# Rescheduling of the second layer norm's transposes, modulation and high/low split against the first up-projection matmuls

A Trainium2 kernel in Tile, reviewed for correctness before it was run.

## The reference

~~~python
import jax, jax.numpy as jnp
from jax import lax
import numpy as np
D_MODEL = 2048
BATCH = 1
SEQ = 256
DEPTH = 1
NSA_HEADS = 8
NSA_GROUPS = 2
NSA_HPG = NSA_HEADS // NSA_GROUPS
NSA_HD = 128
CMP_LEN = 32
CMP_STRIDE = 16
CMP_HID = 256
SLC_LEN = 64
SLC_TOPK = 16
WINDOW = 512
Q_BLOCK = 128
ML_HEADS = 4
ML_DQK = 128
ML_DV = 256
ML_CHUNK = 64
ML_CONV = 4
D_FF = 5632
FFN_CONV = 3
ALPHA = (2 * DEPTH) ** 0.25
BETA = (8 * DEPTH) ** -0.25
LN_EPS = 1e-5
NEG_INF = -1e30
IN_SIZES = (NSA_HEADS * NSA_HD, 3 * 2 * NSA_GROUPS * NSA_HD, 3 * NSA_HEADS,
            2 * ML_HEADS * ML_DQK, ML_HEADS * ML_DV, 2 * ML_HEADS, ML_HEADS * ML_DV, 2 * D_MODEL)
IN_COLS = (NSA_HEADS * NSA_HD + 3 * 2 * NSA_GROUPS * NSA_HD + 3 * NSA_HEADS
           + 2 * ML_HEADS * ML_DQK + ML_HEADS * ML_DV + 2 * ML_HEADS + ML_HEADS * ML_DV + 2 * D_MODEL)
kernel_name = "nsa_mlstm_convffn_hybrid"
def layer_norm(x, gain=None, bias=None):
    xf = x.astype(jnp.float32)
    mu = jnp.mean(xf, axis=-1, keepdims=True)
    var = jnp.mean(jnp.square(xf - mu), axis=-1, keepdims=True)
    y = (xf - mu) * lax.rsqrt(var + LN_EPS)
    if gain is not None:
        y = y * gain.astype(jnp.float32) + bias.astype(jnp.float32)
    return y.astype(x.dtype)
def masked_softmax(s, mask):
    p = jax.nn.softmax(jnp.where(mask, s, NEG_INF), axis=-1)
    return jnp.where(mask, p, 0.0)
def causal_dwconv(x, w, b):
    k, ch = w.shape
    y = lax.conv_general_dilated(x, w[:, None, :].astype(x.dtype), window_strides=(1,),
                                 padding=[(k - 1, 0)], dimension_numbers=('NWC', 'WIO', 'NWC'),
                                 feature_group_count=ch)
    return y + b.astype(x.dtype)
def compress_blocks(k, pe, w1, w2):
    b, s, g, hd = k.shape
    n_ch = s // CMP_STRIDE
    r = CMP_LEN // CMP_STRIDE
    ch = k.reshape(b, n_ch, CMP_STRIDE, g, hd)
    blocks = jnp.concatenate([ch[:, j:n_ch - r + 1 + j] for j in range(r)], axis=2)
    blocks = blocks + pe[None, None, :, None, :].astype(k.dtype)
    flat = blocks.transpose(0, 1, 3, 2, 4).reshape(b, n_ch - r + 1, g, CMP_LEN * hd)
    return jax.nn.gelu(flat @ w1) @ w2
def nsa_attention(q, kv, gate_raw, cmp_pe, cmp_w1, cmp_w2):
    b, s, _ = q.shape
    q = q.reshape(b, s, NSA_GROUPS, NSA_HPG, NSA_HD)
    kv = kv.reshape(b, s, 3, 2, NSA_GROUPS, NSA_HD)
    gates = jax.nn.sigmoid(gate_raw).reshape(b, s, NSA_GROUPS, NSA_HPG, 3)
    scale = NSA_HD ** -0.5
    kc = compress_blocks(kv[:, :, 0, 0], cmp_pe[0], cmp_w1[0], cmp_w2[0])
    vc = compress_blocks(kv[:, :, 0, 1], cmp_pe[1], cmp_w1[1], cmp_w2[1])
    n_cmp = kc.shape[1]
    n_slc = s // SLC_LEN
    ks = kv[:, :, 1, 0].reshape(b, n_slc, SLC_LEN, NSA_GROUPS, NSA_HD).transpose(0, 3, 1, 2, 4)
    vs = kv[:, :, 1, 1].reshape(b, n_slc, SLC_LEN, NSA_GROUPS, NSA_HD).transpose(0, 3, 1, 2, 4)
    pad = ((0, 0), (WINDOW, 0), (0, 0), (0, 0))
    kw = jnp.pad(kv[:, :, 2, 0], pad)
    vw = jnp.pad(kv[:, :, 2, 1], pad)
    c_start = jnp.arange(n_cmp) * CMP_STRIDE
    s_start = jnp.arange(n_slc) * SLC_LEN
    overlap = ((c_start[:, None] < s_start[None, :] + SLC_LEN)
               & (c_start[:, None] + CMP_LEN > s_start[None, :])).astype(jnp.float32)
    n_sel = min(SLC_TOPK, n_slc)
    n_blk = s // Q_BLOCK
    q_blocks = q.reshape(b, n_blk, Q_BLOCK, NSA_GROUPS, NSA_HPG, NSA_HD).swapaxes(0, 1)
    g_blocks = gates.reshape(b, n_blk, Q_BLOCK, NSA_GROUPS, NSA_HPG, 3).swapaxes(0, 1)
    bidx = jnp.arange(b)[:, None, None, None]
    gidx = jnp.arange(NSA_GROUPS)[None, :, None, None]
    slc_ids = jnp.arange(n_slc)
    def block(args):
        blk, qb, gb = args
        t = blk * Q_BLOCK + jnp.arange(Q_BLOCK)
        s_c = jnp.einsum('bqghd,bngd->bghqn', qb, kc, preferred_element_type=jnp.float32) * scale
        mask_c = (c_start + CMP_LEN - 1)[None, :] <= t[:, None]
        p_c = masked_softmax(s_c, mask_c)
        o_c = jnp.einsum('bghqn,bngd->bqghd', p_c, vc)
        imp = jnp.sum(p_c, axis=2) @ overlap
        cur = t // SLC_LEN
        forced = (slc_ids[None, :] == 0) | (slc_ids[None, :] == cur[:, None]) | (slc_ids[None, :] == cur[:, None] - 1)
        valid = s_start[None, :] <= t[:, None]
        score = jnp.where(forced, 1e6, jnp.where(valid, imp, -1.0))
        idx = lax.top_k(score, n_sel)[1]
        k_sel = ks[bidx, gidx, idx]
        v_sel = vs[bidx, gidx, idx].reshape(b, NSA_GROUPS, Q_BLOCK, n_sel * SLC_LEN, NSA_HD)
        s_s = jnp.einsum('bqghd,bgqnld->bghqnl', qb, k_sel, preferred_element_type=jnp.float32) * scale
        s_s = s_s.reshape(b, NSA_GROUPS, NSA_HPG, Q_BLOCK, n_sel * SLC_LEN)
        pos = idx[..., None] * SLC_LEN + jnp.arange(SLC_LEN)
        mask_s = (pos <= t[None, None, :, None, None]).reshape(b, NSA_GROUPS, 1, Q_BLOCK, n_sel * SLC_LEN)
        p_s = masked_softmax(s_s, mask_s)
        o_s = jnp.einsum('bghqm,bgqmd->bqghd', p_s, v_sel)
        kwb = lax.dynamic_slice_in_dim(kw, blk * Q_BLOCK, WINDOW + Q_BLOCK, axis=1)
        vwb = lax.dynamic_slice_in_dim(vw, blk * Q_BLOCK, WINDOW + Q_BLOCK, axis=1)
        kpos = blk * Q_BLOCK - WINDOW + jnp.arange(WINDOW + Q_BLOCK)
        mask_w = (kpos[None, :] <= t[:, None]) & (kpos[None, :] > t[:, None] - WINDOW) & (kpos[None, :] >= 0)
        s_w = jnp.einsum('bqghd,bkgd->bghqk', qb, kwb, preferred_element_type=jnp.float32) * scale
        p_w = masked_softmax(s_w, mask_w)
        o_w = jnp.einsum('bghqk,bkgd->bqghd', p_w, vwb)
        gbf = gb.astype(jnp.float32)
        return gbf[..., 0:1] * o_c + gbf[..., 1:2] * o_s + gbf[..., 2:3] * o_w
    out = lax.map(block, (jnp.arange(n_blk), q_blocks, g_blocks))
    return out.swapaxes(0, 1).reshape(b, s, NSA_HEADS * NSA_HD).astype(q.dtype)
def mlstm(qk, v, if_raw, o_raw, conv_w, conv_b, gate_b, norm_g):
    b, s, _ = qk.shape
    qk = jax.nn.silu(causal_dwconv(qk, conv_w, conv_b))
    q, k = jnp.split(qk, 2, axis=-1)
    gi = (if_raw + gate_b).astype(jnp.float32)
    i_pre = gi[..., :ML_HEADS]
    log_f = jax.nn.log_sigmoid(gi[..., ML_HEADS:])
    nc = s // ML_CHUNK
    def chunks(a, d):
        return a.reshape(b, nc, ML_CHUNK, ML_HEADS, d).transpose(1, 0, 3, 2, 4).astype(jnp.float32)
    def gchunks(a):
        return a.reshape(b, nc, ML_CHUNK, ML_HEADS).transpose(1, 0, 3, 2)
    qc = chunks(q, ML_DQK)
    kc = chunks(k, ML_DQK) * (ML_DQK ** -0.5)
    vc = chunks(v, ML_DV)
    causal = jnp.tril(jnp.ones((ML_CHUNK, ML_CHUNK), dtype=bool))
    def body(carry, xs):
        c_st, n_st, m_st = carry
        qt, kt, vt, ig, lf = xs
        bcum = jnp.cumsum(lf, axis=-1)
        dmat = jnp.where(causal, bcum[..., :, None] - bcum[..., None, :] + ig[..., None, :], NEG_INF)
        inter = bcum + m_st[..., None]
        m_t = jnp.maximum(inter, jnp.max(dmat, axis=-1))
        w_inter = jnp.exp(inter - m_t)
        smat = jnp.einsum('bhtd,bhsd->bhts', qt, kt) * jnp.exp(dmat - m_t[..., None])
        num = w_inter[..., None] * jnp.einsum('bhtd,bhvd->bhtv', qt, c_st) + jnp.einsum('bhts,bhsv->bhtv', smat, vt)
        den = w_inter * jnp.einsum('bhtd,bhd->bht', qt, n_st) + jnp.sum(smat, axis=-1)
        h = num / jnp.maximum(jnp.abs(den), jnp.exp(-m_t))[..., None]
        b_last = bcum[..., -1]
        a = b_last[..., None] - bcum + ig
        m_new = jnp.maximum(b_last + m_st, jnp.max(a, axis=-1))
        decay = jnp.exp(b_last + m_st - m_new)
        wa = jnp.exp(a - m_new[..., None])
        c_new = decay[..., None, None] * c_st + jnp.einsum('bhs,bhsv,bhsd->bhvd', wa, vt, kt)
        n_new = decay[..., None] * n_st + jnp.einsum('bhs,bhsd->bhd', wa, kt)
        return (c_new, n_new, m_new), h
    init = (jnp.zeros((b, ML_HEADS, ML_DV, ML_DQK), jnp.float32),
            jnp.zeros((b, ML_HEADS, ML_DQK), jnp.float32),
            jnp.zeros((b, ML_HEADS), jnp.float32))
    _, h = lax.scan(body, init, (qc, kc, vc, gchunks(i_pre), gchunks(log_f)))
    h = h.transpose(1, 0, 3, 2, 4).reshape(b, s, ML_HEADS, ML_DV)
    mu = jnp.mean(h, axis=-1, keepdims=True)
    var = jnp.mean(jnp.square(h - mu), axis=-1, keepdims=True)
    h = ((h - mu) * lax.rsqrt(var + LN_EPS)).reshape(b, s, ML_HEADS * ML_DV) * norm_g.astype(jnp.float32)
    return (h * jax.nn.sigmoid(o_raw.astype(jnp.float32))).astype(qk.dtype)
def token_mixer(h, w_in, cmp_pe, cmp_w1, cmp_w2, ml_conv_w, ml_conv_b, ml_gate_b, ml_norm_g,
                w_br_nsa, w_br_ml, w_o):
    proj = h @ w_in
    offs = np.cumsum(IN_SIZES)[:-1].tolist()
    nsa_q, nsa_kv, nsa_g, ml_qk, ml_v, ml_if, ml_o, merge_g = jnp.split(proj, offs, axis=-1)
    y_nsa = nsa_attention(nsa_q, nsa_kv, nsa_g, cmp_pe, cmp_w1, cmp_w2)
    y_ml = mlstm(ml_qk, ml_v, ml_if, ml_o, ml_conv_w, ml_conv_b, ml_gate_b, ml_norm_g)
    g_nsa, g_ml = jnp.split(jax.nn.sigmoid(merge_g), 2, axis=-1)
    merged = g_nsa * (y_nsa @ w_br_nsa) + g_ml * (y_ml @ w_br_ml)
    return merged @ w_o
def conv_ffn(h, w_up, conv_w, conv_b, w_down):
    a, g = jnp.split(h @ w_up, 2, axis=-1)
    a = causal_dwconv(a, conv_w, conv_b)
    return (jax.nn.silu(a) * g) @ w_down
def setup_inputs(seed: int = 0) -> dict:
    key = jax.random.key(seed)
    ks = jax.random.split(key, 24)
    def nrm(k, shape, scale):
        return jax.random.normal(k, shape, jnp.float32) * scale
    d = D_MODEL
    ml_qk_w = 2 * ML_HEADS * ML_DQK
    f_bias = jnp.linspace(3.0, 6.0, ML_HEADS)[None, :] + nrm(ks[9], (DEPTH, ML_HEADS), 0.1)
    i_bias = nrm(ks[10], (DEPTH, ML_HEADS), 0.1)
    return {
        "x": nrm(ks[0], (BATCH, SEQ, d), 1.0),
        "c": nrm(ks[1], (BATCH, d), 1.0),
        "w_ada": nrm(ks[2], (DEPTH, d, 6 * d), d ** -0.5),
        "b_ada": nrm(ks[3], (DEPTH, 6 * d), 0.01),
        "w_in": nrm(ks[4], (DEPTH, d, IN_COLS), d ** -0.5),
        "cmp_pe": nrm(ks[5], (DEPTH, 2, CMP_LEN, NSA_HD), 0.02),
        "cmp_w1": nrm(ks[6], (DEPTH, 2, CMP_LEN * NSA_HD, CMP_HID), (CMP_LEN * NSA_HD) ** -0.5),
        "cmp_w2": nrm(ks[7], (DEPTH, 2, CMP_HID, NSA_HD), CMP_HID ** -0.5),
        "ml_conv_w": nrm(ks[8], (DEPTH, ML_CONV, ml_qk_w), ML_CONV ** -0.5),
        "ml_conv_b": nrm(ks[11], (DEPTH, ml_qk_w), 0.01),
        "ml_gate_b": jnp.concatenate([i_bias, f_bias], axis=-1),
        "ml_norm_g": 1.0 + nrm(ks[12], (DEPTH, ML_HEADS * ML_DV), 0.02),
        "w_br_nsa": nrm(ks[13], (DEPTH, NSA_HEADS * NSA_HD, d), (NSA_HEADS * NSA_HD) ** -0.5),
        "w_br_ml": nrm(ks[14], (DEPTH, ML_HEADS * ML_DV, d), (ML_HEADS * ML_DV) ** -0.5),
        "w_o": nrm(ks[15], (DEPTH, d, d), BETA * d ** -0.5),
        "w_up": nrm(ks[16], (DEPTH, d, 2 * D_FF), d ** -0.5),
        "ffn_conv_w": nrm(ks[17], (DEPTH, FFN_CONV, D_FF), FFN_CONV ** -0.5),
        "ffn_conv_b": nrm(ks[18], (DEPTH, D_FF), 0.01),
        "w_down": nrm(ks[19], (DEPTH, D_FF, d), BETA * D_FF ** -0.5),
        "ln_g": 1.0 + nrm(ks[20], (DEPTH, 2, d), 0.02),
        "ln_b": nrm(ks[21], (DEPTH, 2, d), 0.01),
    }
def reference(x, c, w_ada, b_ada, w_in, cmp_pe, cmp_w1, cmp_w2, ml_conv_w, ml_conv_b, ml_gate_b,
              ml_norm_g, w_br_nsa, w_br_ml, w_o, w_up, ffn_conv_w, ffn_conv_b, w_down, ln_g, ln_b):
    c_act = jax.nn.silu(c)
    for l in range(DEPTH):
        mod = (c_act @ w_ada[l] + b_ada[l])[:, None, :]
        sh1, sc1, g1, sh2, sc2, g2 = jnp.split(mod, 6, axis=-1)
        h = layer_norm(x) * (1.0 + sc1) + sh1
        y = token_mixer(h, w_in[l], cmp_pe[l], cmp_w1[l], cmp_w2[l], ml_conv_w[l], ml_conv_b[l],
                        ml_gate_b[l], ml_norm_g[l], w_br_nsa[l], w_br_ml[l], w_o[l])
        x = layer_norm(ALPHA * x + g1 * y, ln_g[l, 0], ln_b[l, 0])
        h = layer_norm(x) * (1.0 + sc2) + sh2
        y = conv_ffn(h, w_up[l], ffn_conv_w[l], ffn_conv_b[l], w_down[l])
        x = layer_norm(ALPHA * x + g2 * y, ln_g[l, 1], ln_b[l, 1])
    return x
_drawn_inputs = setup_inputs
def setup_inputs(seed=0):
    import zlib
    import numpy as np
    out = dict(_drawn_inputs(seed))
    spreads = {}
    factors = {'b_ada': 6.782,
     'cmp_pe': 198.59,
     'ml_conv_b': 23.334,
     'ml_norm_g': 92.963,
     'ffn_conv_b': 22.893,
     'ln_b': 3.865}
    for name, (base, spread) in spreads.items():
        noise = np.random.default_rng([zlib.crc32(name.encode()), seed]).standard_normal(out[name].shape)
        drawn = base * np.exp(spread * noise) if base else spread * noise
        out[name] = __import__('jax').numpy.asarray(drawn.astype(out[name].dtype))
    for name, factor in factors.items():
        out[name] = (out[name] * factor).astype(out[name].dtype)
    return out
~~~

## The kernel before

This version passed the check below.

Parts that the change does not touch are left out, as marked.

~~~python
from contextlib import ExitStack
import concourse.bass as bass
import concourse.tile as tile
from concourse import mybir
from concourse._compat import with_exitstack
F32 = mybir.dt.float32
F32R = mybir.dt.float32r
AF = mybir.ActivationFunctionType
ALU = mybir.AluOpType
AX = mybir.AxisListType
PSUM = bass.MemoryType.PSUM
P = 128
S = 256
D = 2048
KD = D // P
H, G, HPG, HD = 8, 2, 4, 128
NCMP = 15
CMP_LEN, CMP_STRIDE = 32, 16
MH, MDV = 4, 256
DFF = 5632
KF = DFF // P
ALPHA = 2 ** 0.25
EPS = 1e-5
NEG = -1e30
SCALE = HD ** -0.5
NBLK = 24
NDOWN = 3 * 11 + 2 * 6
NEV = 100
GROUPS = (3, 4, 5, 4)
GR1 = 1.0
UR = 0.5
NT2 = 8
RATES = (1.0, 0.7, 0.55)
WB = (7, 4, 4)
NU0, NU1 = 4, 1
WARM = 20
OFFB, OFFA, OFFN = 16, 48, 64
PLACE = (16, 48)
MORD = (0, 2, 1, 3)
PTV = 2
YA = 2
ACOLS = 2596
AW = 392
A_MO, A_G, A_IF, A_V, A_MV = 0, 1024, 1048, 1056, 1568
C_ID, C_U, C_CADD, C_C01, C_SEL, C_ONE, C_N = 0, 128, 256, 288, 320, 352, 360
(R_C, R_BADA, R_CW, R_CB, R_PE, R_NG, R_N) = (0, 16, 112, 144, 152, 216, 224)
R_FB, R_FN = 3 * KF, 4 * KF
@with_exitstack
def build(ctx: ExitStack, tc: tile.TileContext, d, out, dbg=None):
# ... lines 50 to 54 left out
    p0 = ctx.enter_context(tc.tile_pool(name="p0", bufs=1))
    wp = ctx.enter_context(tc.tile_pool(name="wp", bufs=1))
    psm = ctx.enter_context(tc.tile_pool(name="psm", bufs=4, space=PSUM))
    psa = ctx.enter_context(tc.tile_pool(name="psa", bufs=4, space=PSUM))
    cst = p0.tile([P, C_N], F32, name="cst")
    prm = p0.tile([P, R_N], F32, name="prm")
    nc.sync.dma_start(prm, d["prm"])
    nc.sync.dma_start(cst, d["cst"])
    epsc = p0.tile([P, 1], F32, name="epsc")
    nc.vector.memset(epsc, EPS)
    modc = p0.tile([P, 6, KD], F32, name="modc")
    parts = p0.tile([P, 2, KD, 2], F32, name="parts")
    st0 = p0.tile([P, 4, 6], F32, name="st_0", tag="st", bufs=2)
    msk = p0.tile([P, P], F32, name="msk", tag="t2", bufs=NT2)
    xt = p0.tile([P, 2, D], F32, name="xt", tag="t16")
# ... lines 70 to 77 left out
    qsel = cst[:, C_SEL:C_SEL + 1]
    def mm(o, lhsT, rhs, start, stop):
        nc.tensor.matmul(o, lhsT, rhs, start=start, stop=stop)
    def t2(shape, name, dt=F32):
        return p0.tile(shape, dt, name=name, tag="t2", bufs=NT2)
    def bank(pool, name, dt=F32):
        return pool.tile([P, 512], dt, name=name, tag="b")
    def load(src):
        n = src.shape[-1]
        t = wp.tile([P, 1024], F32, name="w", tag="w", bufs=WB[0])
# ... lines 88 to 90 left out
    def behind(ins, other):
        tc.add_manual_dep(ins.ins, other.ins.name, mybir.DependencyInfo(
            mybir.DependencyClass.NoSync, mybir.DependencyReason.DATA), reason="order")
    def load_split(src, off=0, offl=None):
        n = src.shape[-1]
        t = load(src)
        wh = wp.tile([P, 1024 + OFFN], F32R, name="wh", tag="wh", bufs=WB[1])[:, off:off + 1024]
        wl = wp.tile([P, 1024 + OFFN], F32R, name="wl", tag="wl", bufs=WB[2])
# ... lines 99 to 116 left out
    def rstd_steps(var, out_ap, n, nm):
        t = p0.tile([P, 3, 8], F32, name="rs_" + nm, tag="rs", bufs=4)
# ... lines 119 to 141 left out
    crow = p0.tile([P, D], F32, name="crow")
# ... lines 143 to 158 left out
    def ada_cols(m, n, k0, k1, then=None):
# ... lines 160 to 171 left out
        yield last
    def ada_rows(m, dst, c):
        yield from ada_cols(m, 1, 8 * c, 8 * c + 8)
        for _ in range(YA):
# ... lines 176 to 188 left out
    class Ticker:
        def __init__(self):
            self.q, self.credit, self.late = [], 0.0, []
        def add(self, g, front=False):
            self.q.insert(min(1, len(self.q)) if front else len(self.q), g)
        def flush(self):
# ... lines 195 to 216 left out
    pg = gst.enter_context(tc.tile_pool(name="pg", bufs=1))
    def big(name, offset=0):
        t = p0.tile([P, 2 * KD * S + OFFN], F32R, name=name, tag="hT")[:, offset:offset + 2 * KD * S]
        return t.rearrange("p (k a b) -> p k a b", k=KD, a=2)
    hT = big("hT")
    nT = pg.tile([P, KD, S], F32, name="nT", tag="u16")
    def ln_stats(src, nm):
        st = p0.tile([P, 4, 6], F32, name="st_" + nm, tag="st", bufs=2)
# ... lines 225 to 229 left out
    def ln_start(st, nm):
        mv = p0.tile([P, 3], F32, name="mv_" + nm, tag="mv", bufs=4)
# ... lines 232 to 234 left out
        return mv, steps
    def ln_aggr(st, nm):
        mv, steps = ln_start(st, nm)
        for _ in steps:
# ... lines 239 to 278 left out
    gates0 = pg.tile([P, OFFN + 2 * NU0 * 512], F32, name="gates0", tag="gates0")[:, OFFN:]
    gates0 = gates0.rearrange("p (u t n) -> p u t n", u=NU0, t=2)
    ast = ExitStack()
    pa = ast.enter_context(tc.tile_pool(name="pa", bufs=1))
    identr = pa.tile([P, P], F32R, name="identr")
    maskr = pa.tile([P, P], F32R, name="maskr")
    nc.vector.tensor_copy(identr, ident)
    nc.vector.tensor_copy(maskr, msk)
    accC = pa.tile([P, 4, S], F32, name="accC", tag="c4")
    KT = pa.tile([P, G, 2, 2, P], F32, name="KT")
    accQ = pa.tile([P, H, S], F32, name="accQ")
    MV1 = MDV + 1
    accM = pa.tile([P, 8, S], F32, name="accM", tag="m8")
    projA = pa.tile([P, 2, ACOLS], F32, name="projA")
# ... lines 293 to 305 left out
    kcT = pa.tile([P, 2, 16], F32, name="kcT")
    vcm = pa.tile([16, 2, P], F32, name="vcm")
    def compress():
# ... lines 309 to 311 left out
        for kv in range(2):
            xe = pa.tile([P, 32, 2, 16], F32, name="xe", tag="xe")
# ... lines 314 to 334 left out
            gt = pa.tile([P, 2, 32], F32, name="gT%d" % kv)
# ... lines 336 to 360 left out
    gsig = pa.tile([P, 2, 24], F32, name="gsig")
    gview = gsig.rearrange("p t (h b) -> p t h b", b=3)
    so = projA[:, :, A_MO:A_MO + 1024]
    gb = pa.tile([P, 8], F32, name="gb")
    nc.sync.dma_start(gb, d["ml_gate_b"][0:1, :].to_broadcast([P, 8]))
    gif = pa.tile([P, 2, 8], F32, name="gif")
    sm = pa.tile([P, 8, 2, 4], F32, name="sm")
    lf, mn, fc, uc, mc, em, den, rr = [sm[:, i] for i in range(8)]
    sc8 = pa.tile([P, 3, 16], F32, name="sc8")
# ... lines 370 to 434 left out
    for gi, kn in enumerate(GROUPS):
# ... lines 436 to 466 left out
        for c in range(6):
            pss = [bank(psm, "ps_a%d" % t) for t in range(2)]
            aw = AW if c < 4 else 512
            for k in range(k0, k0 + kn):
                wh, wl = next(wa if c < 4 else wv)
                for t in range(2):
                    mm_a(pss[t][:, :aw], hT, k, t, wh, wl, k == k0, k == k0 + kn - 1)
                if not nxt and c in (3, 4) and (k - k0) % 2:
                    next(steps)
            for t in range(2):
                dst, src = projA[:, t, c * AW:(c + 1) * AW], pss[t][:, :aw]
                if c >= 4:
                    dst = mv1[:, t, 2 * c - 8:2 * c - 6, :MDV]
                    src = src.rearrange("p (h v) -> p h v", v=MDV)
                if gi == 0:
                    nc.scalar.copy(dst, src)
                else:
                    nc.vector.tensor_add(dst, src, dst)
            if not nxt:
                if c == 2:
                    while comp:
                        work()
                    misc = pa.tile([P, 4, S], F32, name="misc", tag="c4")
                    steps = gate_steps(misc)
                    next(steps)
        k0 += kn
        if nxt:
# ... lines 494 to 498 left out
    def rows_gen(w, i0, tiles, xT, nm):
        pss = [bank(psm, "ps_%s%d" % (nm, t)) for t in range(2)]
        for i in range(tiles):
            wh, wl = load_split(w[i0 + i])
# ... lines 503 to 515 left out
    def fill_gen():
        for u in range(NU0 + NU1):
# ... lines 518 to 520 left out
            if u < NU0:
                for t in range(2):
                    nc.scalar.copy(gates0[:, u, t, :], pss[t])
            else:
                held[u] = pss
    filler = fill_gen()
    def fill(n):
        for _ in range(n):
            if next(filler, 1) is None:
                tk.tick(RATES[0])
    y_nsaT = pg.tile([P, H, 2, S], F32R, name="y_nsaT", tag="u16")
    y_mlT = p0.tile([P, 8, 2, S], F32R, name="y_mlT", tag="t16")
    nT4 = misc[0:4, 2:4, :].rearrange("p a b -> p (a b)")
    Pc = misc[:, 1, :].rearrange("p (t h n) -> p t h n", t=2, h=H)
    nev = [0]
    def evac(dst, src):
        nev[0] += 1
        (nc.vector.tensor_copy if nev[0] % NEV == 0 else nc.scalar.copy)(dst, src)
    def nsa_probs(g, t):
        Pt = []
        l8 = pa.tile([P, 4, 2], F32, name="l8", tag="l8", bufs=2)
        nm = pa.tile([P, 4, 2], F32, name="nm", tag="nm", bufs=2)
        mr = maskr[:, None, :]
        for b in range(2 if t == 0 else 4):
            ps = bank(psa, "ps_s")
            hs = (2 * b, 2 * b + 1) if t == 0 else (b,)
            for i, hh in enumerate(hs):
                h = g * HPG + hh
                n = 256 * (t + 1)
                q = accQ[:, h, t * P:(t + 1) * P]
                mm(ps[:, i * 256:i * 256 + n], q,
                   KT[:, g, 0:t + 1].rearrange("p t w k -> p (t w k)"), True, False)
                o = ps[:, i * 256 + n - 256:i * 256 + n]
                mm(o.rearrange("p (w k) -> p w k", w=2), identr, mr.to_broadcast([P, 2, P]), False, True)
            pt = t2([P, 2, 2, P], "pt")
            Pt.append(pt)
            src = ps.rearrange("p (a w k) -> p a w k", a=2, w=2)
            if t == 0:
                nmb = nm[:, 2 * b:2 * b + 2, :]
                nc.vector.tensor_reduce(nmb, src, axis=AX.X, op=ALU.max)
            else:
                nmb = nm[:, b, :]
                nc.vector.tensor_reduce(nmb, src.rearrange("p a w k -> p w a k"), axis=AX.XY, op=ALU.max)
            nc.vector.tensor_scalar(nmb, nmb, -SCALE, None, op0=ALU.mult)
            if t == 0:
                for i in range(2):
                    for w in range(2):
                        nc.scalar.activation(pt[:, i, w, :], src[:, i, w, :], AF.Exp,
                                             bias=nm[:, 2 * b + i, w:w + 1], scale=SCALE,
                                             accum_out=l8[:, 2 * b + i, w:w + 1])
            else:
                for w in range(2):
                    nc.scalar.activation(pt[:, :, w, :], src[:, :, w, :], AF.Exp,
                                         bias=nm[:, b, w:w + 1], scale=SCALE,
                                         accum_out=l8[:, b, w:w + 1])
        nc.vector.reciprocal(l8, l8)
        nc.vector.tensor_mul(l8, l8, gview[:, t, g * HPG:(g + 1) * HPG, 1:3])
        for b, pt in enumerate(Pt):
            if b % PTV == 0:
                if t == 0:
                    sc = l8[:, 2 * b:2 * b + 2, :, None].to_broadcast([P, 2, 2, P])
                else:
                    sc = l8[:, b, None, :, None].to_broadcast([P, 2, 2, P])
                nc.vector.tensor_tensor(pt, pt, sc, op=ALU.mult)
                continue
            for w in range(2):
                if t == 0:
                    for i in range(2):
                        nc.scalar.activation(pt[:, i, w, :], pt[:, i, w, :], AF.Copy,
                                             scale=l8[:, 2 * b + i, w:w + 1])
                else:
                    nc.scalar.activation(pt[:, :, w, :], pt[:, :, w, :], AF.Copy, scale=l8[:, b, w:w + 1])
        return Pt
    def nsa_out(g, t, Pt):
        psy = bank(psa, "ps_y")
        blocks = [(tt, w) for tt in range(t + 1) for w in range(2)] + [None]
        late = None
        for i, blk in enumerate(blocks):
            n = P if blk else 16
            ps = bank(psa, "ps_pT")
            for hh in range(HPG):
                if blk is None:
                    src = Pc[:, t, g * HPG + hh, :]
                else:
                    src = Pt[hh // 2][:, hh % 2, blk[1], :] if t == 0 else Pt[hh][:, blk[0], blk[1], :]
                nc.tensor.transpose(ps[:n, hh * P:(hh + 1) * P], src, ident)
            pT = t2([P, 512], "pT")
            evac(pT[:n], ps[:n])
            if late is not None:
                late()
            v = vcm[:, g, :] if blk is None else projA[:, blk[0], A_V + (blk[1] * 2 + g) * P:
                                                       A_V + (blk[1] * 2 + g + 1) * P]
            late = lambda v=v, pT=pT, n=n, i=i: mm(psy, v, pT[:n], i == 0, i == len(blocks) - 1)
            yield
        late()
        src = psy.rearrange("p (h k) -> p h k", h=HPG)
        hi = y_nsaT[:, g * HPG:(g + 1) * HPG, 0, t * P:(t + 1) * P]
        nc.scalar.copy(hi, src)
        nc.vector.tensor_sub(y_nsaT[:, g * HPG:(g + 1) * HPG, 1, t * P:(t + 1) * P], src, hi)
    stm = pa.tile([P, MH, 2, 6], F32, name="stm")
    mvm = pa.tile([P, MH, 2, 2], F32, name="mvm")
    def ml_weights(h):
        ps = bank(psa, "ps_w")
        mm(ps[:, :384], ident[0:4, h:h + 1].to_broadcast([4, P]), nT4[:, :384], True, False)
        mm(ps.rearrange("p (a b) -> p a b", a=2)[:, :, :P], maskr,
           identr[:, None, :].to_broadcast([P, 2, P]), False, True)
        W = t2([P, 384], "W%d" % h)
        nc.scalar.activation(W[:, :256], ps[:, :256], AF.Exp, bias=uc[:, 0, h:h + 1])
        nc.scalar.activation(W[:, 256:384], ps[:, 256:384], AF.Exp, bias=uc[:, 1, h:h + 1])
        ps = bank(psa, "ps_S")
        mm(ps[:, 0:256], accM[:, 4 + h, 0:P], accM[:, h, :], True, True)
        mm(ps[:, 256:384], accM[:, 4 + h, P:S], accM[:, h, P:S], True, True)
        nc.vector.scalar_tensor_tensor(W, ps[:, :384], SCALE, W, op0=ALU.mult, op1=ALU.mult)
        return W
    def ml_num(h, W):
        pn = [bank(psa, "ps_n") for _ in range(2)]
        mm(pn[0][:, :MV1], W[:, 0:P], mv1[:, 0, h], True, True)
        mm(pn[1][:, :MV1], W[:, P:2 * P], mv1[:, 0, h], True, False)
        mm(pn[1][:, :MV1], W[:, 2 * P:3 * P], mv1[:, 1, h], False, True)
        for t in range(2):
            nc.scalar.copy(num[:, h, t], pn[t][:, :MDV])
            nc.vector.tensor_copy(den[:, t, h:h + 1], pn[t][:, MDV:MV1])
        for t in range(2):
            nc.vector.bn_stats(stm[:, h, t, :], num[:, h, t, :])
            nc.vector.bn_aggr(mvm[:, h, t, :], stm[:, h, t, :])
    def ml_norm():
        nc.vector.scalar_tensor_tensor(rr, den, -1.0, den, op0=ALU.mult, op1=ALU.max)
        nc.vector.tensor_tensor(rr, rr, em, op=ALU.max)
        nc.vector.reciprocal(rr, rr)
        vr = pa.tile([P, 2, 4], F32, name="vr")
        rs = pa.tile([P, 2, 4], F32, name="rs2")
# ... lines 652 to 655 left out
        nc.vector.scalar_tensor_tensor(vr, rs, -1.0, mvm[:, :, :, 0].rearrange("p h t -> p t h"),
                                       op0=ALU.mult, op1=ALU.mult)
        for h in range(MH):
            for t in range(2):
                nc.scalar.activation(num[:, h, t, :], num[:, h, t, :], AF.Identity,
                                     bias=vr[:, t, h:h + 1], scale=rs[:, t, h:h + 1])
                nc.vector.tensor_mul(num[:, h, t, :], num[:, h, t, :],
                                     so[:, t, h * MDV:(h + 1) * MDV])
    def ml_out(h):
        ps = bank(psa, "ps_yT")
        for c in range(2):
            for t in range(2):
                nc.tensor.transpose(ps[:, (2 * c + t) * P:(2 * c + t + 1) * P],
                                    num[:, h, t, c * P:(c + 1) * P], ident)
        for c in range(2):
            ng = prm[:, R_NG + 2 * h + c:R_NG + 2 * h + c + 1]
            src, hi = ps[:, c * S:(c + 1) * S], y_mlT[:, 2 * h + c, 0, :]
            nc.scalar.activation(hi, src, AF.Copy, scale=ng)
            nc.vector.scalar_tensor_tensor(y_mlT[:, 2 * h + c, 1, :], src, ng, hi,
                                           op0=ALU.mult, op1=ALU.subtract)
    Ws, Pts = [], {}
    def probs(g, t):
# ... lines 678 to 681 left out
    with tc.manual_schedule(engines={mybir.EngineType.PE}):
# ... lines 683 to 686 left out
        for h in range(MH):
            Ws.append(ml_weights(h))
            fill(1)
        probs(0, 0)
        fill(2)
        num = pa.tile([P, MH, 2, MDV], F32, name="num", tag="m8")
# ... lines 693 to 717 left out
    pm = mst.enter_context(tc.tile_pool(name="pm", bufs=1))
    g1 = pm.tile([P, D], F32, name="g1")
    for c in (1, 0):
        tk.add(ada_rows(2, g1, c), True)
    mgT = pm.tile([P, KD, 2, S], F32R, name="mgT")
    def turn_merged(c, tmps):
        for t in range(2):
            ps = bank(psa, "ps_mT")
            for i in range(4):
                nc.tensor.transpose(ps[:, i * P:(i + 1) * P], tmps[t][:, i * P:(i + 1) * P], ident)
            src = ps.rearrange("p (i s) -> p i s", i=4)
            hi, lo = [mgT[:, 4 * c:4 * c + 4, h, t * P:(t + 1) * P] for h in range(2)]
            nc.scalar.copy(hi, src)
            nc.vector.tensor_sub(lo, src, hi)
    def sigmoids(dst, src):
        for t in range(2):
            nc.scalar.activation(dst[t], src[t], AF.Sigmoid)
        return dst
    gts = ExitStack()
    pgt = gts.enter_context(tc.tile_pool(name="pgt", bufs=1))
    def gate_tiles():
        return [pgt.tile([P, 512], F32, name="gt", tag="gt", bufs=6) for _ in range(2)]
# ... lines 740 to 742 left out
    for c in MORD:
        both = []
        for kind, yT in ((1, y_mlT), (0, y_nsaT)):
# ... lines 746 to 757 left out
            if turn_late:
                turn_late()
                turn_late = None
            both.append(gt)
        for t in range(2):
            nc.vector.tensor_add(both[0][t], both[0][t], both[1][t])
        turn_late = lambda c=c, tmps=both[0]: turn_merged(c, tmps)
    dump("mgT", mgT.bitcast(F32))
    xz = p0.tile([P, 2, D], F32, name="xz", tag="t16")
    lnr = pg.tile([P, 2, D], F32, name="lnr", tag="u16")
    def load_x():
        for t in range(2):
            nc.sync.dma_start(xz[:, t, :], d["x"][t * P:(t + 1) * P, :])
    def load_ln(dst, i):
        nc.sync.dma_start(dst[:, 0, :], d["ln_g"][i:i + 1, :].to_broadcast([P, D]))
        nc.sync.dma_start(dst[:, 1, :], d["ln_b"][i:i + 1, :].to_broadcast([P, D]))
    def residual_steps(ps, t, c0, cn, grow, first, st):
        tmp = t2([P, 512], "zt")[:, :cn]
        z = xz[:, t, c0:c0 + cn]
        nc.vector.tensor_mul(tmp, ps[:, :cn], grow[:, c0:c0 + cn])
        yield
        if first:
            nc.vector.scalar_tensor_tensor(z, z, ALPHA, tmp, op0=ALU.mult, op1=ALU.add)
        else:
            nc.vector.tensor_add(z, z, tmp)
        yield
        if st is not None:
            for c in range(c0, c0 + cn, 256):
                nc.vector.bn_stats(st[t][:, c // 256, :], xz[:, t, c:c + 256])
        yield
    def run(g):
        for _ in g:
            pass
    def residual(*a):
        run(residual_steps(*a))
    def proj_rows(xT, kn, w, base, grow, first, st, hold, rate, nm, hooks=(), defer=False):
        n = 0
        hooks = dict(hooks)
        for c in range(3):
            pss = [bank(psm, "ps_%s%d" % (nm, t)) for t in range(2)]
            for i in range(kn // 2):
                wh, wl = load_split(w[base + n])
# ... lines 800 to 808 left out
            for t in range(2):
                residual(pss[t], t, c * 512, 512, grow, first, st)
        later, fins = [], []
        for c in range(2):
            c0 = 1536 + 256 * c
            pss = [bank(psm, "ps_%s%d" % (nm, t)) for t in range(2)]
            for k0 in range(0, kn, 4):
                m = min(4, kn - k0)
# ... lines 817 to 827 left out
                for t in range(2):
# ... lines 829 to 833 left out
                    else:
                        for f in part:
                            f()
            fins.append(lambda pss=pss, t=1, c0=c0: residual_steps(pss[t], t, c0, 256, grow, first, st))
            residual(pss[0], 0, c0, 256, grow, first, st)
            if not keep:
                run(fins[c]())
            elif c == 0 and not defer:
                later.append(lambda: run(fins[0]()))
        for f in later:
            f()
        return fins
    def scaled(mv, t, c0, cn, lg):
        z = xz[:, t, c0:c0 + cn]
        nc.vector.scalar_tensor_tensor(z, z, mv[:, 0:1], lg[:, c0:c0 + cn], op0=ALU.subtract, op1=ALU.mult)
    def shifted(mv, t, c, lb, acc=None):
        z = xz[:, t, c * 512:(c + 1) * 512]
        nc.vector.scalar_tensor_tensor(z, z, mv[:, 2:3], lb[:, c * 512:(c + 1) * 512],
                                       op0=ALU.mult, op1=ALU.add, accum_out=acc)
    pxs, pools = ExitStack(), []
    st = [p0.tile([P, 8, 6], F32, name="st1_%d" % t, tag="st1_%d" % t) for t in range(2)]
    hold1 = big("hold1", OFFA)
    hold0 = pg.tile([P, OFFN + KD * 256], F32R, name="hold0", tag="gates0")[:, OFFA:OFFA + KD * 256]
    hold0 = hold0.rearrange("p (k a n) -> p k a n", a=2, n=256)
    def hold_o(c, k, m):
        if c == 0 and k < KD // 2:
            return None
        h = hold1[:, k:k + m] if c else hold0[:, k - KD // 2:k - KD // 2 + m]
        return h[:, :, 0], h[:, :, 1]
    def merged():
        turn_late()
        gts.close()
        pools.append(pxs.enter_context(tc.tile_pool(name="px", bufs=1)))
    fins = proj_rows(mgT, KD, d["w_o"], 0, g1, True, st, hold_o, RATES[2], "o",
                     ((2, merged), (4, load_x), (12, lambda: load_ln(lnr, 0)), (22, tk.drain)), True)
    n2 = pg.tile([P, OFFN + 2 * D], F32, name="n2", tag="gates0")[:, OFFN:]
    n2 = n2.rearrange("p (t n) -> p t n", t=2)
    h2T = big("h2T")
    sqs = [p0.tile([P, 12], F32, name="sq%d" % t) for t in range(2)]
    mv2 = [p0.tile([P, 3], F32, name="mv_n%d" % t, tag="mv", bufs=4) for t in range(2)]
    wx = pools[0].tile([P, OFFA + 3 * 1024], F32R, name="wx")
    wy = pm.tile([P, 8 * 1024], F32R, name="wy", tag="mgT")
    zero = t2([P, 512], "zero")
    nc.gpsimd.memset(zero, 0.0)
    def part(buf, off):
        return buf[:, off:off + 1024]
    pairs = [load_split(d["w_up"][i], *PLACE) for i in range(4)]
    high, lowp = [w for w, _ in pairs], [w for _, w in pairs]
    raw = [load(d["w_up"][4 + i]) for i in range(6)]
    high += [part(wx, PLACE[0] + i * 1024) for i in range(3)]
    high += [part(wy, 4160 + PLACE[0] + i * 1024) for i in range(3)]
    lowp += [part(wy, PLACE[1] + i * 1024) for i in range(4)]
    banks = {}
    def open_bank(u, pool):
        b = banks[u] = bank(pool, "ps_up").rearrange("p (t x n) -> p t x n", t=2, x=2)
        mm(b.rearrange("p t x n -> p (t x n)"), zero[:, :P], zero, True, False)
    def up_high(u, t, k0):
        for k in range(k0, k0 + 4):
            w = high[2 * u + k // 8]
            mm(banks[u][:, t], w[:, k % 8 * P:(k % 8 + 1) * P], h2T[:, k, :, t * P:(t + 1) * P], False, False)
    def up_low(u):
        for k in range(KD):
            w = lowp[2 * u + k // 8]
            mm(banks[u][:, :, 0, :], w[:, k % 8 * P:(k % 8 + 1) * P],
               h2T[:, k, 0, :].rearrange("p (t n) -> p t n", t=2), False, k == KD - 1)
    def joined(u):
        o = t2([P, 2, P], "ag")
        b = banks.pop(u)
        nc.scalar.copy(o, b[:, :, 0, :])
        nc.vector.tensor_add(o, b[:, :, 1, :], o)
        return o.rearrange("p t n -> p (t n)")
    def first_norm(t, c0, cn, mv, n):
        sq = sqs[t]
        z = xz[:, t, c0:c0 + cn]
        nc.vector.scalar_tensor_tensor(z, z, mv[:, 2:3], lnr[:, 1, c0:c0 + cn], op0=ALU.mult, op1=ALU.add,
                                       accum_out=sq[:, n:n + 1])
        if n == 0:
            nc.vector.tensor_scalar(sq[:, 8:9], sq[:, 0:1], -1.0 / cn, None, op0=ALU.mult)
        junk = t2([P, 512], "sqj")
        nc.scalar.activation(junk, z, AF.Square, bias=sq[:, 8:9], accum_out=sq[:, 4 + n:5 + n])
    def second_stats(t):
        sq, m = sqs[t], mv2[t]
        m0, s1, s2, dm = [sq[:, 8 + i:9 + i] for i in range(4)]
        nc.vector.tensor_reduce(s1, sq[:, 0:4], axis=AX.X, op=ALU.add)
        nc.vector.tensor_scalar(dm, s1, 1.0 / D, m0, op0=ALU.mult, op1=ALU.add)
        nc.vector.tensor_scalar(m[:, 0:1], s1, 1.0 / D, None, op0=ALU.mult)
        nc.vector.tensor_mul(dm, dm, dm)
        yield
        nc.vector.tensor_reduce(s2, sq[:, 4:8], axis=AX.X, op=ALU.add)
        nc.vector.scalar_tensor_tensor(m[:, 1:2], s2, 1.0 / D, dm, op0=ALU.mult, op1=ALU.subtract)
        yield from rstd_steps(m[:, 1:2], m[:, 2:3], 1, "n%d" % t)
    def second_norm(t, c, dve):
        m = mv2[t]
        z, o = xz[:, t, c * 512:(c + 1) * 512], n2[:, t, c * 512:(c + 1) * 512]
        if dve:
            nc.vector.tensor_scalar(o, z, m[:, 0:1], m[:, 2:3], op0=ALU.subtract, op1=ALU.mult)
        else:
            nc.scalar.activation(o, z, AF.Identity, bias=m[:, 1:2], scale=m[:, 2:3])
    turned = {}
    def turn2(t, g):
        ps = turned[t, g] = bank(psa, "ps_n2")
        for i in range(4):
            k = 4 * g + i
            nc.tensor.transpose(ps[:, i * P:(i + 1) * P], n2[:, t, k * P:(k + 1) * P], ident)
    def modulate(t, g, on_act):
        ps = turned[t, g]
        tmp = turned[t, g] = t2([P, 4, P], "hm")
        for i in range(4):
            k = 4 * g + i
            src = ps[:, i * P:(i + 1) * P]
            if i >= on_act:
                nc.vector.tensor_scalar(tmp[:, i, :], src, modc[:, 4, k:k + 1], modc[:, 3, k:k + 1],
                                        op0=ALU.mult, op1=ALU.add)
            else:
                nc.scalar.activation(tmp[:, i, :], src, AF.Identity, bias=modc[:, 3, k:k + 1],
                                     scale=modc[:, 4, k:k + 1])
        nc.scalar.copy(h2T[:, 4 * g:4 * g + 4, 0, t * P:(t + 1) * P], tmp)
    def low(t, g):
        o = h2T[:, 4 * g:4 * g + 4, :, t * P:(t + 1) * P]
        nc.vector.tensor_sub(o[:, :, 1, :], turned.pop((t, g)), o[:, :, 0, :])
    with tc.manual_schedule(engines={mybir.EngineType.DVE, mybir.EngineType.Activation,
                                     mybir.EngineType.PE}):
        for i in range(3):
            nc.scalar.copy(high[4 + i], raw[i])
        open_bank(0, psm)
        open_bank(1, psm)
        open_bank(4, psa)
        mva, ra = ln_start(st[0], "z0")
        for c in range(2):
            scaled(mva, 0, 1024 * c, 1024, lnr[:, 0, :])
            next(ra)
        run(ra)
        for n in range(4):
            first_norm(0, 512 * n, 512, mva, n)
        sa, sb = second_stats(0), second_stats(1)
        next(sa)
        fa, fb = fins[0](), fins[1]()
        next(fa)
        next(sa)
        nc.scalar.copy(high[7], raw[3])
        next(fa)
        run(sa)
        nmr(mv2[0])
        second_norm(0, 0, True)
        second_norm(0, 1, False)
        turn2(0, 0)
        run(fa)
        next(fb)
        modulate(0, 0, 2)
        low(0, 0)
        next(fb)
        run(fb)
        open_bank(2, psm)
        open_bank(3, psm)
        turn2(0, 1)
        for u in range(4):
            up_high(u, 0, 0)
        mvb, rb = ln_start(st[1], "z1")
        modulate(0, 1, 2)
        second_norm(0, 2, False)
        scaled(mvb, 1, 0, 1024, lnr[:, 0, :])
        next(rb)
        low(0, 1)
        turn2(0, 2)
        for u in range(4):
            up_high(u, 0, 4)
        modulate(0, 2, 2)
        second_norm(0, 3, False)
        next(rb)
        scaled(mvb, 1, 1024, 1024, lnr[:, 0, :])
        run(rb)
        low(0, 2)
        turn2(0, 3)
        for u in range(4):
            up_high(u, 0, 8)
        nc.scalar.copy(high[8], raw[4])
        first_norm(1, 0, 512, mvb, 0)
        modulate(0, 3, 2)
        first_norm(1, 512, 512, mvb, 1)
        low(0, 3)
        for u in range(4):
            up_high(u, 0, 12)
        first_norm(1, 1024, 512, mvb, 2)
        first_norm(1, 1536, 512, mvb, 3)
        nc.scalar.copy(high[9], raw[5])
        for k in range(0, KD, 4):
            up_high(4, 0, k)
        next(sb)
        next(sb)
        run(sb)
        nmr(mv2[1])
        dump("x1", xz)
        for g in range(4):
            second_norm(1, g, g % 2 == 0)
            turn2(1, g)
            if g:
                for u in range(5):
                    up_high(u, 1, 4 * g - 4)
            modulate(1, g, 2)
            low(1, g)
        for u in range(5):
            up_high(u, 1, 12)
        for i in range(4):
            nc.vector.tensor_sub(lowp[4 + i], raw[i], high[4 + i])
        for u in range(4):
            up_low(u)
        for i in range(4, 6):
            wl = wp.tile([P, 1024 + OFFN], F32R, name="wl", tag="wl", bufs=WB[2])
            lowp.append(part(wl, PLACE[1]))
            nc.vector.tensor_sub(lowp[4 + i], raw[i], high[4 + i])
        up_low(4)
    dump("h2T", h2T.bitcast(F32))
    pxs.close()
    mst.close()
    gst.close()
    pf = ctx.enter_context(tc.tile_pool(name="pf", bufs=1))
    KH = KF // 2
    uTt = pf.tile([P, KH, 2, S], F32R, name="uTt")
    g2 = pf.tile([P, D], F32, name="g2")
    lnr2 = pf.tile([P, 2, D], F32, name="lnr2")
    padu = pf.tile([P, OFFA], F32, name="padu")
    hold2 = pf.tile([P, KH - KD, 2, 256], F32R, name="hold2")
    ffn = pf.tile([P, R_FN], F32, name="ffn")
    nc.sync.dma_start(ffn, d["ffn"])
    def up(j, value=None):
        ps = bank(psm, "ps_up")
        for b in range(2) if value is None else (1,):
            for hf in range(2):
                wh, wl = load_split(d["w_up"][j * 4 + b * 2 + hf], *PLACE)
                for k in range(8):
                    mm_b(ps[:, b * S:(b + 1) * S], wh, wl, k, h2T, hf * 8 + k, hf == 0 and k == 0,
                         hf == 1 and k == 7)
                tk.tick(UR)
        conv_gate(j, ps[:, :S] if value is None else value, ps[:, S:])
    def conv_gate(j, a, gate):
        fw = lambda i: ffn[:, 3 * j + i:3 * j + i + 1]
        av = t2([P, S], "av")
        nc.scalar.activation(av, a, AF.Identity, bias=ffn[:, R_FB + j:R_FB + j + 1], scale=fw(2))
        for i in (1, 0):
            sh = 2 - i
            nc.vector.scalar_tensor_tensor(av[:, sh:], a[:, :S - sh], fw(i), av[:, sh:],
                                           op0=ALU.mult, op1=ALU.add)
        nc.scalar.activation(av, av, AF.Silu)
        nc.vector.tensor_mul(av, av, gate)
        u = uTt[:, j % KH]
        nc.scalar.copy(u[:, 0, :], av)
        nc.vector.tensor_sub(u[:, 1, :], av, u[:, 0, :])
    for j in range(2):
        conv_gate(j, joined(2 * j), joined(2 * j + 1))
    for j in range(2, KH):
        up(j, joined(4) if j == 2 else None)
        if j == 2:
            for c in range(2):
                tk.add(ada_rows(5, g2, c))
    tk.drain()
    load_ln(lnr2, 1)
    proj_rows(uTt, KH, d["w_down"], 0, g2, True, None, None, 0, "d")
    for j in range(KH, KF):
        up(j)
    st3 = [p0.tile([P, 8, 6], F32, name="st3_%d" % t, tag="st1_%d" % t) for t in range(2)]
    hold3 = big("hold3", OFFA)
    def hold(c, k, m):
        if c == 0:
            return None
        h = hold3[:, k:k + m] if k < KD else hold2[:, k - KD:k - KD + m]
        return h[:, :, 0], h[:, :, 1]
    fins = proj_rows(uTt, KH, d["w_down"], NDOWN, g2, False, st3, hold, 0, "d")
    run(fins[1]())
    for t in range(2):
        mv = ln_aggr(st3[t], "o%d" % t)
        for c in range(4):
            scaled(mv, t, 512 * c, 512, lnr2[:, 0, :])
            shifted(mv, t, c, lnr2[:, 1, :])
            nc.sync.dma_start(out[t * P:(t + 1) * P, c * 512:(c + 1) * 512],
                              xz[:, t, c * 512:(c + 1) * 512])
def _pack_rows(w):
    import numpy as np
    K = w.shape[0]
# ... lines 1112 to 1115 left out
    t = t.reshape(kp // 512, 4, P, 2, 256).transpose(3, 0, 2, 1, 4)
    r.append(np.ascontiguousarray(t).reshape(-1, P, 1024))
    return np.concatenate(r)
def _pack_b(w, kn):
    K, N = w.shape
    a = w.reshape(K // (P * kn), kn, P, N // P, P)
    return a.transpose(3, 0, 2, 1, 4)
def _pack_u(w, cw, per):
    import numpy as np
    K, N = w.shape
    a = w.reshape(K // P, P, N // cw, cw).transpose(2, 0, 1, 3).reshape(-1, per, P, cw)
    return np.ascontiguousarray(a.transpose(0, 2, 1, 3)).reshape(-1, P, per * cw)
def _pack_a(w, cw):
    import numpy as np
    K, N = w.shape
    a = w.reshape(K // (2 * P), 2, P, N // cw, cw).transpose(3, 0, 2, 1, 4)
    return np.ascontiguousarray(a).reshape(N // cw * (K // (2 * P)), P, 2 * cw)
def pack(inputs):
# ... lines 1134 to 1150 left out
    q = np.zeros((P, R_N), np.float32)
    q[:, R_C:R_C + KD] = f["c"][0].reshape(KD, P).T
    q[:, R_BADA:R_BADA + 96] = f["b_ada"][0].reshape(96, P).T
    q[:, R_CW:R_CW + 32] = f["ml_conv_w"][0].reshape(4, 8, P).transpose(2, 1, 0).reshape(P, 32)
# ... lines 1155 to 1164 left out
    r["ln_b"] = f["ln_b"][0]
    wa = np.ascontiguousarray(f["w_ada"][0].T).reshape(6 * KD, P, 2, 1024)
    r["w_ada"] = np.ascontiguousarray(wa.transpose(0, 2, 1, 3)).reshape(12 * KD, P, 1024)
    w = f["w_in"][0]
    kv = lambda br, k, g: w[:, 1024 + ((br * 2 + k) * 2 + g) * P:1024 + ((br * 2 + k) * 2 + g + 1) * P]
# ... lines 1170 to 1176 left out
    for kn in GROUPS:
        rows = slice(k0 * P, (k0 + kn) * P)
        tb.append(_pack_u(bc[rows], P, 8))
        ta.append(_pack_u(ac[rows, :A_MV], AW, 2))
        tv.append(_pack_u(ac[rows, A_MV:], 512, 2))
        k0 += kn
    r["w_in_b"] = np.concatenate(tb)
# ... lines 1184 to 1198 left out
def kernel(**inputs):
# ... lines 1200 to 1203 left out
    from concourse.bass_utils import run_bass_kernel_spmd as _run
    nc = _bacc.Bacc("TRN2", target_bir_lowering=False, num_devices=1, dynamic_dma_scratch_size=1024)
    arrays, args = {}, {}
    for name, a in pack(inputs).items():
        arrays["in_%s_dram" % name] = a
        args[name] = nc.dram_tensor("in_%s_dram" % name, a.shape, _mybir.dt.from_np(a.dtype),
                                    kind="ExternalInput").ap()
    o = nc.dram_tensor("out_0_dram", (S, D), _mybir.dt.float32, kind="ExternalOutput").ap()
    with _tile.TileContext(nc, schedule_with_timeline_sim=True) as tc:
        build(tc, args, o)
    r = _run(nc, [arrays], core_ids=[0])
    return r.results[0]["out_0_dram"].reshape(1, S, D)
~~~

## The change

The hand-ordered section between the output projection and the FFN is rearranged so that the tensor engine starts earlier and waits less. `modulate` is split from the rounding copy (`cast`). Each transpose bank is assigned to one evacuating engine, with `turn2` taking "A", "D" or "AD", and transposes and casts are issued ahead of the subtractions that form the low parts. Short matmuls on a zero tile (`idle`) keep the tensor engine occupied while the second token tile's statistics are computed.

~~~diff
--- before.py
+++ after.py
@@ -929,29 +929,42 @@
             nc.vector.tensor_scalar(o, z, m[:, 0:1], m[:, 2:3], op0=ALU.subtract, op1=ALU.mult)
         else:
             nc.scalar.activation(o, z, AF.Identity, bias=m[:, 1:2], scale=m[:, 2:3])
     turned = {}
-    def turn2(t, g):
-        ps = turned[t, g] = bank(psa, "ps_n2")
-        for i in range(4):
-            k = 4 * g + i
-            nc.tensor.transpose(ps[:, i * P:(i + 1) * P], n2[:, t, k * P:(k + 1) * P], ident)
-    def modulate(t, g, on_act):
-        ps = turned[t, g]
-        tmp = turned[t, g] = t2([P, 4, P], "hm")
-        for i in range(4):
-            k = 4 * g + i
-            src = ps[:, i * P:(i + 1) * P]
-            if i >= on_act:
-                nc.vector.tensor_scalar(tmp[:, i, :], src, modc[:, 4, k:k + 1], modc[:, 3, k:k + 1],
-                                        op0=ALU.mult, op1=ALU.add)
-            else:
-                nc.scalar.activation(tmp[:, i, :], src, AF.Identity, bias=modc[:, 3, k:k + 1],
-                                     scale=modc[:, 4, k:k + 1])
-        nc.scalar.copy(h2T[:, 4 * g:4 * g + 4, 0, t * P:(t + 1) * P], tmp)
+    def turn2(t, g, engines):
+        n = 4 // len(engines)
+        turned[t, g] = []
+        for e, on in enumerate(engines):
+            ps = bank(psa, "ps_n2")
+            turned[t, g].append((ps, 4 * g + n * e, n, on))
+            for i in range(n):
+                k = 4 * g + n * e + i
+                nc.tensor.transpose(ps[:, i * P:(i + 1) * P], n2[:, t, k * P:(k + 1) * P], ident)
+    def modulate(t, g):
+        tmp = t2([P, 4, P], "hm")
+        for ps, k0, n, on in turned[t, g]:
+            for i in range(n):
+                k = k0 + i
+                src, dst = ps[:, i * P:(i + 1) * P], tmp[:, k % 4, :]
+                if on == "D":
+                    nc.vector.tensor_scalar(dst, src, modc[:, 4, k:k + 1], modc[:, 3, k:k + 1],
+                                            op0=ALU.mult, op1=ALU.add)
+                else:
+                    nc.scalar.activation(dst, src, AF.Identity, bias=modc[:, 3, k:k + 1],
+                                         scale=modc[:, 4, k:k + 1])
+        turned[t, g] = tmp
+    def cast(t, g):
+        nc.scalar.copy(h2T[:, 4 * g:4 * g + 4, 0, t * P:(t + 1) * P], turned[t, g])
     def low(t, g):
         o = h2T[:, 4 * g:4 * g + 4, :, t * P:(t + 1) * P]
         nc.vector.tensor_sub(o[:, :, 1, :], turned.pop((t, g)), o[:, :, 0, :])
+    def units(n, t, g):
+        for u in range(n):
+            up_high(u, t, 4 * g)
+    def idle(u, n):
+        b = banks[u].rearrange("p t x n -> p (t x n)")
+        for _ in range(n):
+            mm(b[:, :P], zero[:, :P], zero[:, :P], False, False)
     with tc.manual_schedule(engines={mybir.EngineType.DVE, mybir.EngineType.Activation,
                                      mybir.EngineType.PE}):
         for i in range(3):
             nc.scalar.copy(high[4 + i], raw[i])
@@ -975,65 +988,80 @@
         run(sa)
         nmr(mv2[0])
         second_norm(0, 0, True)
         second_norm(0, 1, False)
-        turn2(0, 0)
+        second_norm(0, 2, True)
+        turn2(0, 0, "A")
+        turn2(0, 1, "A")
+        modulate(0, 0)
+        cast(0, 0)
         run(fa)
-        next(fb)
-        modulate(0, 0, 2)
-        low(0, 0)
-        next(fb)
         run(fb)
+        mvb, rb = ln_start(st[1], "z1")
         open_bank(2, psm)
         open_bank(3, psm)
-        turn2(0, 1)
-        for u in range(4):
-            up_high(u, 0, 0)
-        mvb, rb = ln_start(st[1], "z1")
-        modulate(0, 1, 2)
-        second_norm(0, 2, False)
+        low(0, 0)
+        units(4, 0, 0)
+        modulate(0, 1)
+        cast(0, 1)
         scaled(mvb, 1, 0, 1024, lnr[:, 0, :])
         next(rb)
+        second_norm(0, 3, False)
+        scaled(mvb, 1, 1024, 1024, lnr[:, 0, :])
         low(0, 1)
-        turn2(0, 2)
-        for u in range(4):
-            up_high(u, 0, 4)
-        modulate(0, 2, 2)
-        second_norm(0, 3, False)
-        next(rb)
-        scaled(mvb, 1, 1024, 1024, lnr[:, 0, :])
         run(rb)
+        turn2(0, 2, "A")
+        units(4, 0, 1)
+        modulate(0, 2)
+        cast(0, 2)
+        first_norm(1, 0, 512, mvb, 0)
+        turn2(0, 3, "D")
+        units(4, 0, 2)
+        modulate(0, 3)
         low(0, 2)
-        turn2(0, 3)
-        for u in range(4):
-            up_high(u, 0, 8)
+        first_norm(1, 512, 512, mvb, 1)
+        cast(0, 3)
         nc.scalar.copy(high[8], raw[4])
-        first_norm(1, 0, 512, mvb, 0)
-        modulate(0, 3, 2)
-        first_norm(1, 512, 512, mvb, 1)
+        first_norm(1, 1024, 512, mvb, 2)
         low(0, 3)
-        for u in range(4):
-            up_high(u, 0, 12)
-        first_norm(1, 1024, 512, mvb, 2)
+        units(4, 0, 3)
         first_norm(1, 1536, 512, mvb, 3)
-        nc.scalar.copy(high[9], raw[5])
-        for k in range(0, KD, 4):
+        for k in range(0, 8, 4):
             up_high(4, 0, k)
+        idle(4, 6)
         next(sb)
         next(sb)
+        nc.scalar.copy(high[9], raw[5])
         run(sb)
         nmr(mv2[1])
         dump("x1", xz)
-        for g in range(4):
-            second_norm(1, g, g % 2 == 0)
-            turn2(1, g)
-            if g:
-                for u in range(5):
-                    up_high(u, 1, 4 * g - 4)
-            modulate(1, g, 2)
-            low(1, g)
-        for u in range(5):
-            up_high(u, 1, 12)
+        second_norm(1, 0, True)
+        second_norm(1, 1, False)
+        second_norm(1, 2, True)
+        turn2(1, 0, "AD")
+        turn2(1, 1, "A")
+        idle(4, 6)
+        for k in range(8, KD, 4):
+            up_high(4, 0, k)
+        modulate(1, 0)
+        cast(1, 0)
+        modulate(1, 1)
+        low(1, 0)
+        cast(1, 1)
+        second_norm(1, 3, False)
+        units(5, 1, 0)
+        turn2(1, 2, "D")
+        modulate(1, 2)
+        low(1, 1)
+        cast(1, 2)
+        units(5, 1, 1)
+        turn2(1, 3, "A")
+        modulate(1, 3)
+        low(1, 2)
+        cast(1, 3)
+        units(5, 1, 2)
+        low(1, 3)
+        units(5, 1, 3)
         for i in range(4):
             nc.vector.tensor_sub(lowp[4 + i], raw[i], high[4 + i])
         for u in range(4):
             up_low(u)
~~~

## The check

The check is the build for the chip, then a run in the instruction-level simulator with its race detector on. The run must end, and the outputs must be finite and agree with the reference within bounds. The ways it can end:

A. it passes
B. a data race: two accesses to the same memory (SBUF, PSUM or DRAM) that nothing orders, a PSUM bank conflict among them
C. a semaphore race: a wait that different increments can meet, or an increment or clear that is not ordered with a wait and can change what the wait sees
D. deadlock or hang: instructions wait on each other for ever, whether the build finds the cycle, the simulator stops, or the run times out
E. NaN or inf turns up in an output or on the way
F. wrong values: finite, but they differ from the reference by more than the check allows
G. a read of memory that was never written or still holds another tile's data, or an access out of bounds
H. the build refuses the kernel: no space, an operand or instruction that the hardware rules do not allow, or a check of the builder such as low-precision accumulation
I. the chip stops the program with an error

## The review, before the run

The section runs under `tc.manual_schedule` for DVE, Activation and PE, so code order is issue order on each engine. Tile derives its dependencies from that same order. A read placed before its producer gets no wait on that producer; the producer only gets a write-after-read wait on the read.

**h2T, per group g and token tile t.** Two instructions fill a group. `cast` writes plane 0 on ACT, and `low` writes plane 1 on DVE through `nc.vector.tensor_sub(o[:, :, 1, :], ...)`. `up_high` reads both planes: `h2T[:, k, :, t * P:(t + 1) * P]`. Every `units(n, t, g)` must therefore follow both `cast(t, g)` and `low(t, g)`.

- t=0, g=0: `low(0, 0)`, then `units(4, 0, 0)`. Correct.
- t=0, g=1: `low(0, 1)`, `run(rb)`, `turn2(0, 2, "A")`, `units(4, 0, 1)`. Correct.
- t=0, g=2: `cast(0, 2)`, `first_norm(1, 0, ...)`, `turn2(0, 3, "D")`, **`units(4, 0, 2)`**, `modulate(0, 3)`, **`low(0, 2)`**. The read precedes the write.
- t=0, g=3: `low(0, 3)`, then `units(4, 0, 3)`. Correct.
- t=1: `low(1, g)` precedes `units(5, 1, g)` for all four groups.
- Unit 4, t=0: k 0 to 7 come after `low(0, 1)` and k 8 to 15 after `low(0, 3)`. Correct.

For g=2, `units` calls `up_high(u, 0, 8)`, which reads k=8..11, plane 1, columns 0..127. The only instruction that writes those elements is `low(0, 2)`, issued later. The old code ran `low(0, 2)` before `up_high(u, 0, 8)`.

The bytes are not fresh either. `h2T = big("h2T")` uses tag `"hT"` in the `bufs=1` pool `p0`, the slot of `hold1 = big("hold1", OFFA)`. Plane 1 of k=8 starts at element (8*2+1)*256 = 4352, inside the range where `hold1` kept split weights. When the first matmul of `units(4, 0, 2)` runs, those bytes still belong to the earlier tile. The simulator refuses such a read. No race should be reported, because `low(0, 2)` is ordered after the read.

**psm banks.** Units 0 and 1 take two; the two deferred residual banks hold the others. `run(fa)` and `run(fb)` both precede `open_bank(2, psm)` and `open_bank(3, psm)`. Safe.

**psa banks.** Unit 4 holds one throughout. The peak is `turn2(1, 0, "AD")` (two) plus `turn2(1, 1, "A")` (one), four in total. Earlier banks are released by preceding `modulate` calls. No slot deadlock.

**t2 slots.** `zero` now lives until the second `idle`. Adding two or three `hm` tiles and a transient `sqj` or `zt` stays below eight.

**High weights.** `high[7]` is copied before the k=8 units. `high[8]` precedes `up_high(4, 0, 0)`, and `high[9]` precedes `up_high(4, 0, 8)`. Safe.

**Second-tile statistics.** `ln_start(st[1], "z1")` follows both deferred residuals. `run(rb)` and both `scaled` calls precede `first_norm(1, 0, ...)`. The `mv` tag serves four tiles here and has four slots. Safe.

**n2.** `second_norm` precedes the matching `turn2` for all eight groups. Safe.

**idle.** It adds zero times zero with start and stop False into the open bank 4, so the values are unchanged. `zero` was set by a memset. Safe.

**turn2 indices.** "AD" gives n=2, k0=4g and 4g+2, and `tmp[:, k % 4, :]` fills all four positions. `turned[t, g]` becomes the tile before `cast` and `low` use it. Safe.

The place that deserves the least trust is `units(4, 0, 2)` standing ahead of `low(0, 2)`. No line closes that suspicion. If the read were let through, stale weights would enter columns of units 0 to 3 and the values would be wrong.

A 3%, B 2%, C 1%, D 2%, E 4%, F 6%, G 80%, H 2%, I 0%

Forecast: G

## The result

The version read memory that it had not written, or went out of bounds.

~~~text
RuntimeError: Attempt to read data for sbuf tensor h2T_6611 (id: 973) accessed memory that's potentially conflicting with
  - hold1_5824 (line 219, id: 865)
~~~

## The repair

A later version passed the same check. Against the failing version:

~~~diff
--- before.py
+++ after.py
@@ -1009,21 +1009,21 @@
         scaled(mvb, 1, 1024, 1024, lnr[:, 0, :])
         low(0, 1)
         run(rb)
         turn2(0, 2, "A")
         units(4, 0, 1)
         modulate(0, 2)
         cast(0, 2)
         first_norm(1, 0, 512, mvb, 0)
         turn2(0, 3, "D")
-        units(4, 0, 2)
         modulate(0, 3)
         low(0, 2)
+        units(4, 0, 2)
         first_norm(1, 512, 512, mvb, 1)
         cast(0, 3)
         nc.scalar.copy(high[8], raw[4])
         first_norm(1, 1024, 512, mvb, 2)
         low(0, 3)
         units(4, 0, 3)
         first_norm(1, 1536, 512, mvb, 3)
         for k in range(0, 8, 4):
             up_high(4, 0, k)
~~~

## Why

`up_high` reads both planes of h2T for four values of k: `h2T[:, k, :, t * P:(t + 1) * P]`. Plane 0 is written by `cast`. Plane 1 is written only by `low`, in `nc.vector.tensor_sub(o[:, :, 1, :], turned.pop((t, g)), o[:, :, 0, :])`. So `units(n, t, g)` needs `cast(t, g)` and `low(t, g)` earlier in the code.

For t=0, g=2 the changed code reads:

~~~python
        turn2(0, 3, "D")
        units(4, 0, 2)
        modulate(0, 3)
        low(0, 2)
~~~

`units(4, 0, 2)` calls `up_high(u, 0, 8)` for u = 0 to 3, which covers k = 8 to 11. `cast(0, 2)` stands above it, so plane 0 is written. `low(0, 2)` stands below it, so plane 1 of those k, columns 0 to 127, is not. Dependencies follow code order. The matmuls therefore get no wait on `low(0, 2)`, and `low(0, 2)` must wait for them as a write after a read.

The address arithmetic gives the tool's text. `big` allocates from `p0` under tag `"hT"`, and that pool has `bufs=1`, so h2T and hold1 share one slot. h2T starts at element 0, and element (k, a, b) lies at 512k + 256a + b. Plane 1 of k = 8 is elements 4352 to 4479. hold1 starts at OFFA = 48 and spans 48 to 8239. Those bytes were still hold1's when read. The message names exactly this pair: `h2T_6611` read, conflicting with `hold1_5824 (line 219, id: 865)`. Line 219 is the allocation inside `big`.

The message gives no instruction and no address, so the choice of k = 8 rests on the trace. The other groups all place `low` before `units`, and so do the reads by unit 4.

The repair removes `units(4, 0, 2)` from its place after `turn2(0, 3, "D")` and puts it after `low(0, 2)`. The matmuls now read bytes that `low` has written and wait for that write. This is a cure, not a silencing: the low part of group 2 now enters the product. Passing `modulate(0, 3)` in the same move is incidental, because only `low(0, 2)` matters.

No engine's instruction order changes. Between the two places stand `modulate(0, 3)`, which is on DVE because that bank was given "D", and `low(0, 2)`, also on DVE. PE still runs the transposes of `turn2(0, 3, "D")` and then the matmuls. Only the direction of one dependency is reversed. It closes no cycle, since `modulate(0, 3)` and `low(0, 2)` need from PE only work that it issues before `units`.

The rest of the change is the same in the version that passed and has nothing to do with the fault: the bank-to-engine assignment, the split-off `cast`, the `idle` matmuls and the new second-tile order.

The evidence does not settle what hold1 bytes lay there, since the lines that fill it are left out. Nor does it settle whether the error would exceed the bounds if the read were allowed.

## On a chip

It would do harm: PE would multiply the old bytes of the hold1 slot as the low part of k = 8 to 11, and units 0 to 3 would carry wrong sums for the first 128 tokens without any error. This rests on the code order and on the Trainium skill's "Trainium Architecture — The Big Picture", by which engines run in parallel and only semaphores order them; it was not run on a chip, and the size of the error is not known.

## The review in hindsight

The review was right in letter and in cause. The deciding step was the list, group by group, of `cast`, `low` and `units`, which left one line out of order: "`first_norm(1, 0, ...)`, `turn2(0, 3, "D")`, **`units(4, 0, 2)`**, `modulate(0, 3)`, **`low(0, 2)`**. The read precedes the write."

The second step separated this from a race or from plain wrong values. It noted that `"hT"` has one slot shared with hold1, so the unwritten plane still belonged to another tile. The tool then named hold1.

One closing was looser than the rest. The t2 slots were said to stay "below eight" without listing the live tiles. The repaired version allocates the same tiles and passed, so nothing came of it.

## What to carry to other kernels

When one step is split into several and the pieces are moved in a hand-ordered section, list every writer of each buffer region for each trip and check that each reader stands below all of them. A half that another engine writes, such as a low part, is easily left behind. Dependencies follow code order, so a read moved above its producer gets no wait on it, and the producer waits for the read instead. Where the buffer reuses another tile's slot, such a read can find the old tile's bytes.
